# Filler matmuls added to the TensorEngine program to keep its clock up across idle stretches

A Trainium2 kernel in raw Bass, reviewed for correctness before it was run.

## The reference

~~~python
import math
import jax, jax.numpy as jnp
from jax import lax
import numpy as np
D_MODEL = 1024
BATCH = 1
SEQ = 256
DEPTH = 2
HEAD_DIM = 64
A_HEADS = D_MODEL // (4 * HEAD_DIM)
B_HEADS = D_MODEL // (2 * HEAD_DIM)
C_HEADS = D_MODEL // HEAD_DIM
A_QK = A_HEADS * 2 * HEAD_DIM
A_VW = A_HEADS * 2 * HEAD_DIM
B_W = B_HEADS * HEAD_DIM
C_W = C_HEADS * HEAD_DIM
EVEN_SPLITS = (A_QK, 2 * A_QK, 2 * A_QK + A_VW, 2 * A_QK + A_VW + B_W,
               2 * A_QK + A_VW + 2 * B_W, 2 * A_QK + A_VW + 3 * B_W)
EVEN_IN = 2 * A_QK + A_VW + 3 * B_W + B_HEADS
EVEN_OUT = A_VW + B_W
N_GROUPS = 4
N_EXPERTS = 8
TOP_K = 2
D_EXPERT = D_MODEL // 2
ROPE_THETA = 10000.0
Q_BLOCK = 128
RMS_EPS = 1e-6
FORGET_BIAS = 3.0
MAX_POS_OFFSET = 1024
kernel_name = 'hybrid_diff_fox_stickbreak_hmoe'
def rms_norm(x, g):
    xf = x.astype(jnp.float32)
    y = xf * lax.rsqrt(jnp.mean(xf * xf, axis=-1, keepdims=True) + RMS_EPS)
    return (y * g.astype(jnp.float32)).astype(x.dtype)
def rope(x, positions):
    d = x.shape[-1]
    half = d // 2
    inv = ROPE_THETA ** (-2.0 * jnp.arange(half, dtype=jnp.float32) / d)
    ang = positions.astype(jnp.float32)[..., None] * inv
    cos = jnp.cos(ang)[:, :, None, :]
    sin = jnp.sin(ang)[:, :, None, :]
    xf = x.astype(jnp.float32)
    x1, x2 = xf[..., :half], xf[..., half:]
    return jnp.concatenate([x1 * cos - x2 * sin, x2 * cos + x1 * sin], axis=-1).astype(x.dtype)
def causal_mask(i0, i1, strict):
    t = jnp.arange(i0, i1)[:, None]
    s = jnp.arange(i1)[None, :]
    return (t > s) if strict else (t >= s)
def sweep_query_blocks(block_fn, seq):
    return jnp.concatenate([block_fn(i0, i0 + Q_BLOCK) for i0 in range(0, seq, Q_BLOCK)], axis=1)
def diff_fox_mixer(h, positions, w_in, b_f, qn_a, kn_a, lam, subln_g, qn_b, kn_b, w_out, layer_idx):
    bsz, seq, _ = h.shape
    scale = HEAD_DIM ** -0.5
    proj = h @ w_in
    qa, ka, va, qb, kb, vb, fb = jnp.split(proj, list(EVEN_SPLITS), axis=-1)
    qa = rope(rms_norm(qa.reshape(bsz, seq, 2 * A_HEADS, HEAD_DIM), qn_a), positions)
    ka = rope(rms_norm(ka.reshape(bsz, seq, 2 * A_HEADS, HEAD_DIM), kn_a), positions)
    qa = qa.reshape(bsz, seq, A_HEADS, 2, HEAD_DIM)
    ka = ka.reshape(bsz, seq, A_HEADS, 2, HEAD_DIM)
    va = va.reshape(bsz, seq, A_HEADS, 2 * HEAD_DIM)
    lambda_init = 0.8 - 0.6 * math.exp(-0.3 * layer_idx)
    lam32 = lam.astype(jnp.float32)
    lam_full = (jnp.exp(jnp.sum(lam32[0] * lam32[1])) - jnp.exp(jnp.sum(lam32[2] * lam32[3]))
                + lambda_init)
    def diff_block(i0, i1):
        s = jnp.einsum('bqhcd,bkhcd->bhcqk', qa[:, i0:i1], ka[:, :i1]).astype(jnp.float32) * scale
        p = jax.nn.softmax(jnp.where(causal_mask(i0, i1, False), s, -jnp.inf), axis=-1)
        w = (p[:, :, 0] - lam_full * p[:, :, 1]).astype(va.dtype)
        return jnp.einsum('bhqk,bkhe->bqhe', w, va[:, :i1])
    o_a = sweep_query_blocks(diff_block, seq)
    o_a = rms_norm(o_a, subln_g) * (1.0 - lambda_init)
    qb = rms_norm(qb.reshape(bsz, seq, B_HEADS, HEAD_DIM), qn_b)
    kb = rms_norm(kb.reshape(bsz, seq, B_HEADS, HEAD_DIM), kn_b)
    vb = vb.reshape(bsz, seq, B_HEADS, HEAD_DIM)
    log_f = jax.nn.log_sigmoid((fb + b_f).astype(jnp.float32))
    cum_f = jnp.transpose(jnp.cumsum(log_f, axis=1), (0, 2, 1))
    def fox_block(i0, i1):
        s = (jnp.einsum('bqhd,bkhd->bhqk', qb[:, i0:i1], kb[:, :i1]).astype(jnp.float32) * scale
             + (cum_f[:, :, i0:i1, None] - cum_f[:, :, None, :i1]))
        p = jax.nn.softmax(jnp.where(causal_mask(i0, i1, False), s, -jnp.inf), axis=-1)
        return jnp.einsum('bhqk,bkhd->bqhd', p.astype(vb.dtype), vb[:, :i1])
    o_b = sweep_query_blocks(fox_block, seq)
    o = jnp.concatenate([o_a.reshape(bsz, seq, A_VW), o_b.reshape(bsz, seq, B_W)], axis=-1)
    return o @ w_out
def stick_breaking_mixer(h, w_in, w_out):
    bsz, seq, _ = h.shape
    scale = HEAD_DIM ** -0.5
    q, k, v = jnp.split(h @ w_in, 3, axis=-1)
    q = q.reshape(bsz, seq, C_HEADS, HEAD_DIM)
    k = k.reshape(bsz, seq, C_HEADS, HEAD_DIM)
    v = v.reshape(bsz, seq, C_HEADS, HEAD_DIM)
    def sb_block(i0, i1):
        z = jnp.einsum('bqhd,bkhd->bhqk', q[:, i0:i1], k[:, :i1]).astype(jnp.float32) * scale
        mask = causal_mask(i0, i1, True)
        log_beta = jax.nn.log_sigmoid(z)
        log_keep = jnp.where(mask, jax.nn.log_sigmoid(-z), 0.0)
        later = lax.cumsum(log_keep, axis=3, reverse=True) - log_keep
        a = jnp.where(mask, jnp.exp(log_beta + later), 0.0).astype(v.dtype)
        return jnp.einsum('bhqk,bkhd->bqhd', a, v[:, :i1])
    o = sweep_query_blocks(sb_block, seq)
    return o.reshape(bsz, seq, C_W) @ w_out
def hier_moe(h, w_gr, b_gr, w_er, b_er, w1, w3, w2):
    bsz, seq, d = h.shape
    hf = h.reshape(bsz * seq, d)
    g_prob = jax.nn.softmax((hf @ w_gr + b_gr).astype(jnp.float32), axis=-1)
    g_w, g_idx = lax.top_k(g_prob, 1)
    g_onehot = jax.nn.one_hot(g_idx[:, 0], N_GROUPS, dtype=jnp.float32)
    e_all = (jnp.einsum('nd,gde->nge', hf, w_er) + b_er).astype(jnp.float32)
    e_logits = jnp.einsum('nge,ng->ne', e_all, g_onehot)
    e_w, e_idx = lax.top_k(jax.nn.softmax(e_logits, axis=-1), TOP_K)
    e_w = e_w / jnp.sum(e_w, axis=-1, keepdims=True)
    within = jnp.einsum('nk,nke->ne', e_w, jax.nn.one_hot(e_idx, N_EXPERTS, dtype=jnp.float32))
    gate = ((g_onehot * g_w)[:, :, None] * within[:, None, :]).astype(h.dtype)
    y = jnp.zeros_like(hf)
    for g in range(N_GROUPS):
        hid = (jax.nn.silu(jnp.einsum('nd,edf->nef', hf, w1[g]))
               * jnp.einsum('nd,edf->nef', hf, w3[g]))
        y = y + jnp.einsum('nef,efd->nd', hid * gate[:, g, :, None], w2[g])
    return y.reshape(bsz, seq, d)
def setup_inputs(seed: int = 0) -> dict:
    key = jax.random.key(seed)
    ks = jax.random.split(key, 32)
    f32 = jnp.float32
    def nrm(k, shape, s):
        return jax.random.normal(k, shape, f32) * s
    n_even = (DEPTH + 1) // 2
    n_odd = DEPTH // 2
    D = D_MODEL
    positions = (jnp.arange(SEQ, dtype=jnp.int32)[None, :]
                 + jax.random.randint(ks[2], (BATCH, 1), 0, MAX_POS_OFFSET, dtype=jnp.int32))
    return {
        'x': nrm(ks[0], (BATCH, SEQ, D), 1.0),
        'c': nrm(ks[1], (BATCH, D), 1.0),
        'positions': positions,
        'mod_w': nrm(ks[3], (DEPTH, D, 6 * D), 0.5 * D ** -0.5),
        'mod_b': nrm(ks[4], (DEPTH, 6 * D), 0.02),
        'norm1_g': 1.0 + nrm(ks[5], (DEPTH, D), 0.02),
        'norm2_g': 1.0 + nrm(ks[6], (DEPTH, D), 0.02),
        'ev_w_in': nrm(ks[7], (n_even, D, EVEN_IN), D ** -0.5),
        'ev_b_f': FORGET_BIAS + nrm(ks[8], (n_even, B_HEADS), 0.5),
        'ev_qn_a': 1.0 + nrm(ks[9], (n_even, HEAD_DIM), 0.02),
        'ev_kn_a': 1.0 + nrm(ks[10], (n_even, HEAD_DIM), 0.02),
        'ev_lam': nrm(ks[11], (n_even, 4, HEAD_DIM), 0.1),
        'ev_subln_g': 1.0 + nrm(ks[12], (n_even, 2 * HEAD_DIM), 0.02),
        'ev_qn_b': 1.0 + nrm(ks[13], (n_even, HEAD_DIM), 0.02),
        'ev_kn_b': 1.0 + nrm(ks[14], (n_even, HEAD_DIM), 0.02),
        'ev_w_out': nrm(ks[15], (n_even, EVEN_OUT, D), EVEN_OUT ** -0.5),
        'od_w_in': nrm(ks[16], (n_odd, D, 3 * C_W), D ** -0.5),
        'od_w_out': nrm(ks[17], (n_odd, C_W, D), C_W ** -0.5),
        'moe_w_gr': nrm(ks[18], (DEPTH, D, N_GROUPS), D ** -0.5),
        'moe_b_gr': nrm(ks[19], (DEPTH, N_GROUPS), 0.01),
        'moe_w_er': nrm(ks[20], (DEPTH, N_GROUPS, D, N_EXPERTS), D ** -0.5),
        'moe_b_er': nrm(ks[21], (DEPTH, N_GROUPS, N_EXPERTS), 0.01),
        'moe_w1': nrm(ks[22], (DEPTH, N_GROUPS, N_EXPERTS, D, D_EXPERT), D ** -0.5),
        'moe_w3': nrm(ks[23], (DEPTH, N_GROUPS, N_EXPERTS, D, D_EXPERT), D ** -0.5),
        'moe_w2': nrm(ks[24], (DEPTH, N_GROUPS, N_EXPERTS, D_EXPERT, D), D_EXPERT ** -0.5),
    }
def reference(x, c, positions, mod_w, mod_b, norm1_g, norm2_g, ev_w_in, ev_b_f, ev_qn_a, ev_kn_a,
              ev_lam, ev_subln_g, ev_qn_b, ev_kn_b, ev_w_out, od_w_in, od_w_out, moe_w_gr, moe_b_gr,
              moe_w_er, moe_b_er, moe_w1, moe_w3, moe_w2):
    c_act = jax.nn.silu(c)
    for l in range(DEPTH):
        mod = c_act @ mod_w[l] + mod_b[l]
        shift1, scale1, gate1, shift2, scale2, gate2 = [m[:, None, :] for m in jnp.split(mod, 6, axis=-1)]
        h = rms_norm(x, norm1_g[l]) * (1.0 + scale1) + shift1
        if l % 2 == 0:
            e = l // 2
            mix = diff_fox_mixer(h, positions, ev_w_in[e], ev_b_f[e], ev_qn_a[e], ev_kn_a[e], ev_lam[e],
                                 ev_subln_g[e], ev_qn_b[e], ev_kn_b[e], ev_w_out[e], l)
        else:
            o = l // 2
            mix = stick_breaking_mixer(h, od_w_in[o], od_w_out[o])
        x = x + gate1 * mix
        h = rms_norm(x, norm2_g[l]) * (1.0 + scale2) + shift2
        x = x + gate2 * hier_moe(h, moe_w_gr[l], moe_b_gr[l], moe_w_er[l], moe_b_er[l],
                                 moe_w1[l], moe_w3[l], moe_w2[l])
    return x
_drawn_inputs = setup_inputs
def setup_inputs(seed=0):
    import zlib
    import numpy as np
    out = dict(_drawn_inputs(seed))
    spreads = {}
    factors = {'norm1_g': 6.726,
     'norm2_g': 3.399,
     'ev_qn_a': 8.0,
     'ev_kn_a': 8.0,
     'ev_lam': 2.701,
     'ev_subln_g': 8.0,
     'ev_qn_b': 8.0,
     'ev_kn_b': 8.0,
     'moe_b_gr': 8.0,
     'moe_b_er': 6.251}
    for name, (base, spread) in spreads.items():
        noise = np.random.default_rng([zlib.crc32(name.encode()), seed]).standard_normal(out[name].shape)
        drawn = base * np.exp(spread * noise) if base else spread * noise
        out[name] = __import__('jax').numpy.asarray(drawn.astype(out[name].dtype))
    for name, factor in factors.items():
        out[name] = (out[name] * factor).astype(out[name].dtype)
    return out
~~~

## The kernel before

This version passed the check below.

Parts that the change does not touch are left out, as marked.

~~~python
import math
from contextlib import ExitStack
import numpy as np
import concourse.bass as bass
from concourse import mybir
ALU = mybir.AluOpType
ACT = mybir.ActivationFunctionType
F32 = mybir.dt.float32
I32 = mybir.dt.int32
AX_X = mybir.AxisListType.X
P = 128
D = 1024
T = 256
TT = T // P
KC = D // P
DEPTH = 2
HD = 64
NHH = 16
GROUPS = 4
EXPERTS = 8
NE = GROUPS * EXPERTS
LOGITS = GROUPS + NE
FE = D // 2
FC = FE // P
SEATS = 32
ROUNDS = T // SEATS
QUADS = NE // 4
COL = 512
RING = 6
IN_UNITS = 6
OUT_UNITS = D // COL
FIRST, GATE1, SECOND, GATE2 = range(4)
MOD_ROWS = ((0, 1), (2,), (3, 4), (5,))
MOD_UNITS = (4, 2, 4, 2)
DENSE_ORDER = ([(FIRST, e) for e in range(4)] +
               [("in", 0), (GATE1, 0), ("in", 1), (GATE1, 1), ("in", 2), ("in", 3), ("in", 4), ("in", 5)] +
               [(SECOND, e) for e in range(4)] + [("out", 0), ("out", 1), (GATE2, 0), (GATE2, 1)])
DENSE_UNITS = len(DENSE_ORDER)
MOD_AT = [[DENSE_ORDER.index((g, e)) for e in range(MOD_UNITS[g])] for g in range(4)]
IN_AT = [DENSE_ORDER.index(("in", u)) for u in range(IN_UNITS)]
OUT_AT = [DENSE_ORDER.index(("out", u)) for u in range(OUT_UNITS)]
EARLY_ITEMS = TT * IN_UNITS // 2
LATE_PARTS = [{0: [(6, 0), (6, 1)], 1: [(7, 0), (7, 1)], 2: [(8, 0), (8, 1)], 3: [(9, 0), (9, 1)],
               4: [(10, 0)], 5: [(10, 1)], 6: [(11, 0)], 7: [(11, 1)]},
              {0: [(6, 0), (6, 1)], 1: [(7, 0)], 2: [(7, 1)], 3: [(8, 0), (8, 1)], 4: [(9, 0)], 5: [(9, 1)],
               6: [(10, 0)], 7: [(10, 1)], 8: [(11, 0)], 9: [(11, 1)]}]
def finished(l, step):
    return [i for i, part in LATE_PARTS[l].get(step, []) if part == 1]
EXPERT_SLOTS = RING + 2
PAIR_UNITS = 24
LAST_PAIR = QUADS // 2 - 1
ALONE = (6, 7)
LAST_UNITS = list(range(12)) + [u for u in range(12) if u not in ALONE]
LAG = (2, 3)
SECOND_AT = (8, 10)
LATE_LOADS_AT = 11
ALONE_AT = 15
APART_AT = (2, 7)
SECOND_PART_AT = (14, 14)
SECOND_COLS_AT = (15, 15)
PARTS = (1, 3, 4, 6)
HT_STEPS = 12
O_SQUARE_AT = 11
O_READY_AT = (13, 12)
O_TURN_AT = (14, 13)
O_OUT_AT = (15, 14)
QUAD_UNITS = 12
EXPERT_UNITS = QUAD_UNITS * QUADS
LAYER_UNITS = DENSE_UNITS + EXPERT_UNITS
ATT = P + T
SCALE = HD ** -0.5
EPS = 1e-6
FAR = -1e30
ROPE_THETA = 10000.0
TWO_PI_A = 6.28125
TWO_PI_B = 2.0 ** -10 + 2.0 ** -11 + 2.0 ** -12 + 2.0 ** -13 + 2.0 ** -14 + 2.0 ** -15 + 2.0 ** -16
TWO_PI_C = float(2 * math.pi - TWO_PI_A - TWO_PI_B)
ROUNDER = 1.5 * 2.0 ** 23
PI_BELOW = 3.1415925
EXP_AND_LN = "natural_log_exp_and_others"
def plan_slots():
    filled = [0] * EXPERT_SLOTS
    order = list(range(RING))
    dense, expert = [], []
    for l in range(DEPTH):
        units = []
        lead = min(l, 1)
        for u in range(DENSE_UNITS):
            slot = RING if u < lead else order[(u - lead) % RING]
            filled[slot] += 1
            units.append((slot, filled[slot]))
        dense.append(units)
        turn = (DENSE_UNITS - lead) % RING
        order = order[turn:] + order[:turn]
        cycle = order + [RING, RING + 1]
        expert.append((cycle, [filled[slot] for slot in cycle]))
        for i in range(EXPERT_UNITS - len(ALONE)):
            filled[cycle[i % EXPERT_SLOTS]] += 1
    return dense, expert
DENSE_AT, EXPERT_AT = plan_slots()
SPARE = T
def unit_at(i):
    return LAST_UNITS[i - PAIR_UNITS * LAST_PAIR] if i >= PAIR_UNITS * LAST_PAIR else i % QUAD_UNITS
def released(l, i):
    return l * LAYER_UNITS + DENSE_UNITS + i + 1 + (len(ALONE) if i >= EXPERT_UNITS - QUAD_UNITS + ALONE[0] else 0)
def expert_slot(l, i):
    return EXPERT_AT[l][0][i % EXPERT_SLOTS]
def expert_fill(l, i):
    return 16 * (EXPERT_AT[l][1][i % EXPERT_SLOTS] + i // EXPERT_SLOTS + 1)
PAIR_FILLS = 16 * PAIR_UNITS // EXPERT_SLOTS
class Chain:
    def __init__(self, eng, sem):
        self.eng, self.sem, self.n, self.more = eng, sem, 0, 0
    def link(self, ins):
        self.n += 1
        ins.then_inc(self.sem, 1)
        self.eng.wait_ge(self.sem, self.n + self.more)
class Machine:
    pass
def allocate(nc, ctx):
    m = Machine()
    def sb(name, shape, dt=F32):
        return ctx.enter_context(nc.sbuf_tensor(name, shape, dt))
    def sem(name):
        return ctx.enter_context(nc.semaphore(name))
    m.bank = [ctx.enter_context(nc.psum_tensor(f"bank{i}", [P, COL], F32)) for i in range(8)]
    m.ring = sb("ring", [P, RING, KC * COL])
    m.alone = sb("alone", [P, KC * COL])
    m.tokens = sb("tokens", [P, TT * D + KC * T])
    m.work = sb("work", [P, 8 * COL])
    m.att = sb("att", [P, 6 * ATT])
    m.slots = [m.ring[:, i, :] for i in range(RING)] + [m.work[:, :], m.tokens[:, :]]
    m.x = m.tokens[:, 0:TT * D].rearrange("p (t d) -> p t d", t=TT)
# ... lines 134 to 169 left out
    m.above = sb("above", [P, P])
    m.ones = sb("ones", [P, T])
    m.pick = sb("pick", [P, 2, P])
    m.hot = sb("hot", [P, 4])
# ... lines 174 to 222 left out
    names = """consts eps_ready gate_b_clear rows_ready c_act_done c_ready part_ready cols_made cols_ready row_made row_ready
        rstd_done h0_ready h1_ready hT_turned hT_dve hT_act
        proj_done proj_copied var8_ready rstd8_done qk_normed qk_turned qk_copied f_out f_abs f_exp f_ln f_ready cum_done cum_copied
        ang_ready trig_done lam_ready lam_exp
        scored sc_moved sc_ready prob_done w_ready p_turned pT_copied pv_done o_squared o_ready oT_turned oT_copied
        out_done out_moved x_added carry_ready sb_soft sb_arg sb_exp sb_masked
        x_placed routed r_arg_ready r_exp h_chunked sent_ready ranked over_ready y_ready y1_ready"""
# ... lines 230 to 247 left out
def expert_unit(m, a, l, quad, u, halves=False):
    which, rest = divmod(u, 4)
    w = a[("moe_w1", "moe_w3", "moe_w2")[which]][l]
    v = w.rearrange("g (s j) (p k) f -> (g s) p j (k f)", s=2, p=P)[bass.ds(quad, 1)]
    if which < 2 or not halves:
        v = v[:, :, rest:rest + 1, :]
    else:
# ... lines 255 to 354 left out
IN_ORDER = [[0, 1, 2, 3, 4, 5], [0, 2, 4, 1, 3, 5]]
def program_pool(pool, m):
# ... lines 357 to 360 left out
    pool.memset(m.eps[:, :], EPS).then_inc(m.s["eps_ready"], 1)
    pool.memset(m.ones[:, :], 1.0).then_inc(done, 1)
    pool.memset(m.gate_b[:, :], 0.0).then_inc(m.s["gate_b_clear"], 1)
    pool.memset(m.hot[:, :], 0.0).then_inc(step, 1)
# ... lines 365 to 392 left out
    for b in range(2):
        mask(m.head_row, [[-1, 8], [0, P]], 1, ALU.not_equal, 1.0, base=-64 * b).then_inc(
            step if b == 0 else m.s["rows_ready"], 1)
        pool.wait_ge(step, 13)
    pool.wait_ge(m.s["sc_moved"], NHH)
    pool.memset(m.carry[:, :], 1.0).then_inc(step, 1)
    pool.wait_ge(step, 14)
    for lo, base in ((0, -1), (P, P - 1), (2 * P, -1)):
        mask(m.carry[:, lo:lo + P], [[-1, P]], 1, ALU.is_gt, 0.0, base=base).then_inc(m.s["carry_ready"], 1)
    for hh in range(NHH):
        pool.wait_ge(m.s["sb_exp"], hh + 1)
        pool.tensor_tensor(m.pr[hh % 2][:, :], m.pr[hh % 2][:, :], m.strict[:, :], ALU.mult).then_inc(
            m.s["sb_masked"], 1)
CONSTS = 1 + HD // 2 + 3 + 4 + 2 + 4 + 2
def spread(ap, rows=P):
    return ap.partition_broadcast(rows)
def first_loads(act, m, a):
    act.dma_start(m.x[:, :, :], a["x"].rearrange("b (t p) d -> p (b t) d", p=P)).then_inc(m.got["x"], 16)
    load_mod_cols(act, m, a, 0, FIRST, m.got["mod_cols"])
def small_loads(act, m, a):
    got = m.got["small"]
    act.dma_start(m.pos_i[:, :], a["positions"].rearrange("b (t p) -> p (b t)", p=P),
                  allow_slow_non_contiguous=True).then_inc(got, 16)
    for i, n in enumerate(("ev_qn_a", "ev_kn_a", "ev_qn_b", "ev_kn_b")):
        act.dma_start(m.head_g[:, i, :], spread(a[n][0])).then_inc(got, 16)
    act.dma_start(m.sub_g[:, :], a["ev_subln_g"][0].rearrange("(p a) -> p a", a=1)).then_inc(got, 16)
    act.dma_start(m.lam_in[:, :, :], spread(a["ev_lam"][0])).then_inc(got, 16)
    act.dma_start(m.f_b[:, :], spread(a["ev_b_f"][0])).then_inc(got, 16)
    w_in = a["ev_w_in"][0].rearrange("(p k) n -> p k n", k=KC)
    act.dma_start(m.f_w[:, :, :], w_in[:, :, IN_UNITS * COL:IN_UNITS * COL + 8]).then_inc(got, 16)
def router_loads(eng, m, a):
    for l in range(DEPTH):
        eng.dma_start(m.r_w[:, l, :, 0:GROUPS],
                      a["moe_w_gr"][l].rearrange("(p k) g -> p k g", k=KC)).then_inc(m.got["router"], 16)
        for g in range(GROUPS):
            lo = GROUPS + EXPERTS * g
            eng.dma_start(m.r_w[:, l, :, lo:lo + EXPERTS],
                          a["moe_w_er"][l, g].rearrange("(p k) e -> p k e", k=KC)).then_inc(m.got["router"], 16)
        eng.dma_start(m.r_b[0:1, l, 0:GROUPS], a["moe_b_gr"][l:l + 1, :]).then_inc(m.got["router"], 16)
        eng.dma_start(m.r_b[0:1, l, GROUPS:GROUPS + NE],
                      a["moe_b_er"][l:l + 1].rearrange("a g e -> a (g e)")).then_inc(m.got["router"], 16)
def load_gate_b(eng, m, a, l):
    for i in range(4):
        row = (2, 5)[i // 2]
        eng.dma_start(m.gate_b[32 * i:32 * i + 1, :],
                      a["mod_b"][l:l + 1, row * D + i % 2 * COL:row * D + (i % 2 + 1) * COL]).then_inc(
            m.got["gate_b"], 16)
def load_mod_cols(eng, m, a, l, group, got):
    lo, second = MOD_ROWS[group][0], int(group == SECOND)
    b = a["mod_b"][l].rearrange("(r p k) -> p r k", r=6, k=KC)
    eng.dma_start(m.mod_b[:, l, lo:lo + 2, :], b[:, lo:lo + 2, :]).then_inc(got, 16)
    g = a["norm2_g" if second else "norm1_g"][l].rearrange("(p k) -> p k", k=KC)
    eng.dma_start(m.norm_g[:, second, l, :], g).then_inc(got, 16)
LATE_COLS = ((0, SECOND), (1, FIRST), (1, SECOND))
GATE_B_LOADS = 4
SMALL_LOADS = 9
ROUTER_LOADS = DEPTH * (GROUPS + 3)
def program_tensor(pe, m):
    s, bank = m.s, m.bank
    def full(l, u):
        slot, count = DENSE_AT[l][u]
        pe.wait_ge(m.ring_full[slot], 16 * count)
        return slot
    def mod_products(l, group, e):
        slot = full(l, MOD_AT[group][e])
        if group == SECOND and e == 0:
            pe.wait_ge(s["proj_copied"], TT * IN_UNITS * (l + 1))
        if group == GATE2 and e == 0:
            pe.wait_ge(s["cols_ready"], 2 * l + 2)
        out, rows = bank[mod_bank(group)], KC // MOD_UNITS[group]
        w = (slot_rows if rows == 2 else slot_tall)(m, slot)
        for k in range(rows * e, rows * e + rows):
            for i in range(8 // rows):
                j, first, end = (i, k == 0, k == KC - 1) if rows == 2 else (2 * (k % 2) + i, k < 2, k >= KC - 2)
                last = pe.matmul(out[32 * j:32 * j + 32, :], m.c_wide[:, k, :],
                                 w[:, k - rows * e, i * COL:(i + 1) * COL],
                                 start=first, stop=end, skip_group_check=True, tile_position=(0, 32 * j))
        last.then_inc(m.ring_used, 1)
    def mod_cols(l, group):
        pe.wait_ge(s["part_ready"], PARTS[-1] * l + PARTS[group])
        b = bank[cols_bank(group)]
        for k in range(KC):
            for half in range(2):
                last = pe.matmul(b[64 * half:64 * half + 64, 2 * k:2 * k + 2], m.part[:, 64 * k:64 * k + 64],
                                 m.hot[:, half:4:2], start=True, stop=True, skip_group_check=True,
                                 tile_position=(0, 64 * half))
        last.then_inc(s["cols_made"], 1)
    def mod_row(l, group, half):
        pe.wait_ge(s["part_ready"], PARTS[-1] * l + PARTS[group])
        if group == GATE1 and half == 1:
            pe.wait_ge(s["row_ready"], 4 * l + 1)
        pe.matmul(bank[row_bank(group, half)][:, :], m.pick[:, half, :], m.part[:, :],
                  start=True, stop=True).then_inc(s["row_made"], 1)
    def turn_tokens(n):
        for t in range(TT):
            pe.wait_ge(s["h1_ready" if t else "h0_ready"], n + 1)
            for k in range(KC):
                last = pe.transpose(turned_at(bank, n, k, t), m.h[:, t, k:D:KC], m.ident[:, :])
            last.then_inc(s["hT_turned"], 1)
    def products(b, t, w, ks, cols=COL):
        for k in ks:
            last = pe.matmul(bank[b][:, 0:cols], m.hT[:, k, t * P:(t + 1) * P], w[:, k, :],
                             start=(k == 0), stop=(k == KC - 1))
        return last
    def forget_gates():
        pe.wait_ge(m.got["small"], 16 * SMALL_LOADS)
        for t in range(TT):
            for k in range(KC):
                last = pe.matmul(bank[7][:, 8 * t:8 * t + 8], m.hT[:, k, t * P:(t + 1) * P], m.f_w[:, k, :],
                                 start=(k == 0), stop=(k == KC - 1))
        last.then_inc(s["f_out"], 1)
    def forget_sums():
        pe.wait_ge(s["f_ready"], 2)
        f0, f1 = m.log_f[:, 0, :], m.log_f[:, 1, :]
        pe.matmul(bank[7][:, 16:24], m.upper[:, :], f0, start=True, stop=True)
        pe.matmul(bank[7][:, 24:32], m.ones[:, 0:P], f0, start=True, stop=False)
        pe.matmul(bank[7][:, 24:32], m.upper[:, :], f1, start=False, stop=True)
        f0, f1 = m.log_f2[:, 0, :], m.log_f2[:, 1, :]
        pe.matmul(bank[7][:, 128:256], f0, m.upper[:, :], start=True, stop=True)
        pe.matmul(bank[7][:, 256:384], f0, m.ones[:, 0:P], start=True, stop=False)
        pe.matmul(bank[7][:, 256:384], f1, m.upper[:, :], start=False, stop=True).then_inc(s["cum_done"], 1)
    def project_item(l, i, parts=(0, 1)):
        u, half = divmod(i, 2)
        slot = DENSE_AT[l][IN_AT[u]][0]
        done = TT * IN_UNITS * l
        if 0 in parts:
            full(l, IN_AT[u])
            if i >= EARLY_ITEMS + 2:
                pe.wait_ge(s["proj_copied"], done + i - 1)
            elif i >= 4:
                pe.wait_ge(s["proj_copied"], done + i - 3)
        w = slot_wide(m, slot)
        if l == 1 and u % 3 < 2:
            for c in parts:
                lo = (2 * half + c) * P
                for k in range(KC):
                    last = pe.matmul(bank[proj_bank(i)][:, c * T:(c + 1) * T], w[:, k, lo:lo + P], m.hT[:, k, :],
                                     start=(k == 0), stop=(k == KC - 1))
        else:
            last = products(proj_bank(i), half, w, range(4 * parts[0], 4 * parts[-1] + 4))
        if 1 in parts:
            last.then_inc(s["proj_done"] if half == 0 else m.ring_used, 1)
    def turn_qk(j):
        pe.wait_ge(s["qk_normed"], j + 1)
        if j >= 4:
            pe.wait_ge(s["qk_copied"], j)
        elif j >= 2:
            pe.wait_ge(s["qk_copied"], j - 1)
        for c in range(4):
            last = pe.transpose(bank[turn_bank(j)][:, c * P:(c + 1) * P], m.normed[j % 2][:, c * P:(c + 1) * P],
                                m.ident[:, :])
        last.then_inc(s["qk_turned"], 1)
    def project_early(l):
        for i in range(EARLY_ITEMS):
            project_item(l, i)
            if l == 0 and i == 0:
                forget_gates()
# ... lines 550 to 553 left out
            if i in (1, 3):
                mod_products(l, GATE1, i // 2)
    def scores(l, hh):
        c, a = hh % 8 // 2, 2 * (hh // 8)
        fox = l == 0 and hh >= 8
        if hh == 0:
            pe.wait_ge(s["proj_copied"], TT * IN_UNITS * l + EARLY_ITEMS)
            if l == 0:
                pe.wait_ge(s["qk_copied"], 4)
        if hh == 8:
            pe.wait_ge(s["proj_copied"], TT * IN_UNITS * l + EARLY_ITEMS + 4)
            if l == 0:
                pe.wait_ge(s["qk_copied"], 8)
                pe.wait_ge(s["cum_copied"], 2)
                pe.wait_ge(s["rows_ready"], 2)
        if hh >= 2:
            pe.wait_ge(s["sc_moved"] if l == 0 else s["sb_arg"], hh)
        last = {}
        for t, lo, n in ((0, 0, P), (1, P, T)):
            for half in range(2):
                rows = slice(64 * half, 64 * half + 64)
                last[half] = pe.matmul(bank[half][:, lo:lo + n], m.qk[rows, a, c, t * P:(t + 1) * P],
                                       m.qk[rows, a + 1, c, 0:n], start=True, stop=not fox, skip_group_check=True)
            for half in range(2 if fox else 0):
                rows = slice(64 * half, 64 * half + 64)
                last[half] = pe.matmul(bank[half][:, lo:lo + n], m.head_row[rows, hh - 8 + half, :],
                                       m.cum_k[rows, 0:n], start=False, stop=True, skip_group_check=True)
        for half in range(2):
            last[half].then_inc(s["scored"], 1)
    def turn_weights(l, w, src, n):
        if w >= 1:
            pe.wait_ge(s["pT_copied"], n)
        else:
            pe.wait_ge(s["row_ready"], 4 * l + 2)
        for i in range(3):
            last = pe.transpose(bank[2][:, i * P:(i + 1) * P], src[:, i * P:(i + 1) * P], m.ident[:, :])
        last.then_inc(s["p_turned"], 1)
    def mix_values(l, w, n):
        pe.wait_ge(s["pT_copied"], n + 1)
        if l == 0 and w < 4:
            out, wide = w * 2 * HD, 2 * HD
        else:
            out, wide = ((w - 4) * HD + COL if l == 0 else w * HD), HD
        half, lo = divmod(out, COL)
        if l == 0 and w == 0:
            pe.wait_ge(s["cum_copied"], 2)
        if half == 1 and lo == 0:
            pe.wait_ge(s["proj_copied"], TT * IN_UNITS * (l + 1))
        pT = m.pT[w % 2]
        o0, o1 = (bank[o_bank(half, t)][:, lo:lo + wide] for t in range(TT))
        v0, v1 = (m.v[:, t, out:out + wide] for t in range(TT))
        pe.matmul(o0, pT[:, 0:P], v0, start=True, stop=True, skip_group_check=True)
        pe.matmul(o1, pT[:, P:2 * P], v0, start=True, stop=False, skip_group_check=True)
        pe.matmul(o1, pT[:, 2 * P:3 * P], v1, start=False, stop=True, skip_group_check=True).then_inc(
            s["pv_done"], 1)
    def turn_half(l, half):
        for t in range(TT):
            pe.wait_ge(s["o_ready"], 2 * TT * l + TT * half + t + 1)
            o = m.normed[t][:, :] if l == 0 and half == 0 else m.h[:, t, half * COL:(half + 1) * COL]
            for c in range(4):
                last = pe.transpose(bank[o_bank(half, t)][:, c * P:(c + 1) * P], o[:, c * P:(c + 1) * P],
                                    m.ident[:, :])
            last.then_inc(s["oT_turned"], 1)
    def project_out(l, half, i):
        t, u = divmod(i, OUT_UNITS)
        slot = full(l, OUT_AT[half])
        pe.wait_ge(s["oT_copied"], 2 * TT * l + TT * half + (TT if i else 1))
        if half == 0 and i >= 2:
            pe.wait_ge(s["out_moved"], 8 * l + i - 1)
        if half == 1 and i < 2:
            pe.wait_ge(s["out_moved"], 8 * l + 3 + i)
        w = slot_tall(m, slot)
        for k in range(4):
            last = pe.matmul(bank[out_bank(half, i)][:, :], m.hT[:, 4 * half + k, t * P:(t + 1) * P],
                             w[:, k, u * COL:(u + 1) * COL], start=(k == 0), stop=(k == 3))
        last.then_inc(s["out_done"] if i < 3 else m.ring_used, 1)
    def attend(l):
        for step in range(NHH + LAG[l] + 1):
            if step < NHH and step % 2 == 0:
                scores(l, step)
            hh = step - LAG[l]
            w = weights_of(l, hh)
            if w is not None:
                n = 12 * l + w
                if l == 1:
                    pe.wait_ge(s["sb_masked"], w + 1)
                elif w < 4:
                    pe.wait_ge(s["w_ready"], 2 * (w + 1))
                else:
                    pe.wait_ge(s["prob_done"], 2 * (hh + 1))
                turn_weights(l, w, m.pr[0 if l == 0 and w < 4 else hh % 2], n)
            w = weights_of(l, hh - 1)
            if w is not None:
                mix_values(l, w, 12 * l + w)
            for i, part in LATE_PARTS[l].get(step, []):
                project_item(l, i, (part,))
            if step < 2:
                mod_row(l, GATE1, step)
            if SECOND_AT[l] <= step < SECOND_AT[l] + 4:
                mod_products(l, SECOND, step - SECOND_AT[l])
            if step == SECOND_COLS_AT[l]:
                mod_cols(l, SECOND)
            if l == 0 and 2 <= step < 6:
                turn_qk(step + 2)
            if step == O_TURN_AT[l]:
                turn_half(l, 0)
            if O_OUT_AT[l] <= step < O_OUT_AT[l] + 4:
                project_out(l, 0, step - O_OUT_AT[l])
        turn_half(l, 1)
        for i in range(4):
            project_out(l, 1, i)
    def route(l):
        mod_row(l, GATE2, 0)
        pe.wait_ge(m.got["router"], 16 * ROUTER_LOADS)
        for t in range(TT):
            for done in ("hT_act", "hT_dve"):
                pe.wait_ge(s[done], HT_STEPS * l + 4 * (t + 2))
            b = bank[0][:, LOGITS * t:LOGITS * (t + 1)]
            for k in range(KC):
                pe.matmul(b, m.hT[:, k, t * P:(t + 1) * P], m.r_w[:, l, k, :], start=(k == 0), stop=False)
            last = pe.matmul(b, m.ones[0:1, 0:P], m.r_b[0:1, l, :], start=False, stop=True)
        last.then_inc(s["routed"], 1)
        mod_row(l, GATE2, 1)
        for b in range(4, 8):
            half, t = divmod(b - 4, 2)
            last = pe.matmul(bank[b][:, :], m.ident[:, :], m.x[:, t, half * COL:(half + 1) * COL],
                             start=True, stop=False, skip_group_check=True)
        last.then_inc(s["x_placed"], 1)
        pe.wait_ge(s["sent_ready"], l + 1)
        pe.matmul(bank[1][:, 0:2 * NE], m.above[:, :], m.sent[:, :, :], start=True, stop=False, skip_group_check=True)
        pe.matmul(bank[1][:, NE:2 * NE], m.ones[:, 0:P], m.sent[:, 0, :], start=False, stop=True,
                  skip_group_check=True).then_inc(s["ranked"], 1)
        pe.matmul(bank[0][:, 3 * P:3 * P + NE], m.ones[:, 0:P], m.sent[:, 0, :], start=True, stop=False,
                  skip_group_check=True)
        pe.matmul(bank[0][:, 3 * P:3 * P + NE], m.ones[:, 0:P], m.sent[:, 1, :], start=False, stop=True,
                  skip_group_check=True).then_inc(s["ranked"], 1)
    def quad_of_experts(e, n, seats_made, weights, landed, used, halves=False, end=None):
        pe.wait_ge(e["sel_made"], seats_made)
        for k in range(KC):
            for t in range(TT):
                last = pe.matmul(bank[2 + k // 4][:, (k % 4) * P:(k % 4 + 1) * P],
                                 m.h[:, t, k * P:(k + 1) * P], m.sel[:, t, :],
                                 start=(t == 0), stop=(t == TT - 1), skip_group_check=True)
            if k % 4 == 3:
                last.then_inc(e["gathered"], 1)
        for which in range(2):
            for j in range(4):
                landed(4 * which + j)
            for k in range(KC):
                if which == 0 and k % 4 == 0:
                    pe.wait_ge(e["seated_act" if k else "seated_dve"], 4 * n + 4)
                for j in range(4):
                    last = pe.matmul(bank[which][32 * j:32 * j + 32, :], m.seated[:, k, 32 * j:32 * j + 32],
                                     weights(4 * which + j, k * FE),
                                     start=(k == 0), stop=(k == KC - 1),
                                     skip_group_check=True, tile_position=(0, 32 * j))
                    if k == KC - 1:
                        last.then_inc(used, 1)
        pe.wait_ge(e["gate_made"], n + 1)
        for t in range(TT):
            pe.transpose(bank[3][:, t * P:(t + 1) * P], m.sel_gate[:, t, :], m.ident[:, :])
        pe.wait_ge(e["hid_ready"], n + 1)
        for c in range(FC):
            last = pe.transpose(bank[2][:, c * P:(c + 1) * P], m.hid[:, c:FE:FC], m.ident[:, :])
        last.then_inc(e["turned"], 1)
        pe.wait_ge(e["turned_copied"], 2 * n + 2)
        for c in range(FC):
            if halves and c % 2 == 0:
                landed(8 + c)
                landed(9 + c)
            elif c == 0:
                for j in range(4):
                    landed(8 + j)
            for half in range(2):
                for j in range(4):
                    if halves:
                        w = weights(8 + c // 2 * 2 + j // 2, j % 2 * 2 * D + c % 2 * D + half * COL)
                    else:
                        w = weights(8 + j, c * D + half * COL)
                    last = pe.matmul(bank[half][32 * j:32 * j + 32, :], m.hidT[:, c, 32 * j:32 * j + 32], w,
                                     start=(c == 0), stop=(c == FC - 1),
                                     skip_group_check=True, tile_position=(0, 32 * j))
                    if half == 1 and (c % 2 and j % 2 if halves else c == FC - 1):
                        last.then_inc(used, 1)
        for half in range(2):
            pe.wait_ge(e["y_copied"], 2 * n + half + 1)
            for t in range(TT):
                last = pe.matmul(bank[4 + 2 * half + t][:, :], m.back[:, t, :], m.y_seat[:, half * COL:(half + 1) * COL],
                                 start=False, stop=end is not None, skip_group_check=True)
            if end is not None:
                last.then_inc(end, 1)
    def experts(l):
        e = m.moe[l, "first"]
        pe.wait_ge(s["row_ready"], 4 * (l + 1))
        pe.wait_ge(s["h_chunked"], TT * (l + 1))
        def two_quads(d, last):
            for par in range(2):
                quad, final = 2 * d + par, last and par == 1
                def place(u):
                    return QUAD_UNITS * par + u - (len(ALONE) if final and u > ALONE[1] else 0)
                def weights(u, lo):
                    if final and u == ALONE[0]:
                        return m.alone[:, lo:lo + COL]
                    if final and u == ALONE[1]:
                        return m.apart[lo // (2 * D)][:, lo % (2 * D):lo % (2 * D) + COL]
                    return m.slots[expert_slot(l, place(u))][:, lo:lo + COL]
                def landed(u):
                    if not (final and u in ALONE):
                        i = place(u)
                        pe.wait_ge(m.ring_full[expert_slot(l, i)], expert_fill(l, i) + PAIR_FILLS * d)
                    elif u == ALONE[0]:
                        pe.wait_ge(m.alone_full, 16 * (l + 1))
                    else:
                        for j in range(2):
                            pe.wait_ge(m.apart_full[j], 16 * (l + 1))
                quad_of_experts(e, quad, quad + 1, weights, landed, m.ring_used, final,
                                m.moe[l, "end"] if final else None)
        with pe.Fori(0, LAST_PAIR) as d:
            two_quads(d, False)
        further_rounds(l)
        two_quads(LAST_PAIR, True)
    def further_rounds(l):
        e = m.moe[l, "more"]
        pe.wait_ge(s["over_ready"], l + 1)
        with pe.If(pe.value_load(m.over_i[0:1, 1:2]) > 0):
            with pe.Fori(1, ROUNDS) as r:
                with pe.Fori(0, QUADS) as quad:
                    n = (r - 1) * QUADS + quad
                    def weights(u, lo):
                        return m.slots[u % RING][:, lo:lo + COL]
                    def landed(u):
                        pe.wait_ge(e[f"full{u % RING}"], 32 * n + (16 if u < RING else 32))
                    quad_of_experts(e, n, (r - 1) * (QUADS + 1) + quad + 1, weights, landed, e["used"])
            pe.wait_ge(e["sel_made"], (ROUNDS - 1) * (QUADS + 1) + 1)
    pe.wait_ge(s["consts"], CONSTS)
    pe.wait_ge(s["c_ready"], 1)
    for l in range(DEPTH):
        for e in range(3):
            mod_products(l, FIRST, e)
        turn_tokens(2 * l)
        mod_products(l, FIRST, 3)
        mod_cols(l, FIRST)
        for done in ("hT_act", "hT_dve"):
            pe.wait_ge(s[done], HT_STEPS * l + 4)
        project_early(l)
        attend(l)
        for e in range(2):
            mod_products(l, GATE2, e)
        turn_tokens(2 * l + 1)
        route(l)
        experts(l)
def proj_bank(i):
    return (0, 1, 3, 4)[i % 4] if i < EARLY_ITEMS else 3 + i % 2
def turn_bank(j):
    return 5 + j % 2 if j < 4 else 5
def o_bank(half, t):
    return 6 + t if half == 0 else 4 + t
def out_bank(half, i):
    return 6 + i % 2 if half == 0 or i < 2 else i - 2
def mod_bank(group):
    return (0, 2, 3, 3)[group]
def cols_bank(group):
    return 1 if group == FIRST else 3
def row_bank(group, half):
    return 2 if group == GATE1 else 2 + half
def weights_of(l, hh):
    if not 0 <= hh < NHH:
        return None
    if l == 1:
        return hh
    return hh - 4 if hh >= 8 else hh // 2 if hh % 2 else None
def by_part(ap):
    return ap.rearrange("a (q k) -> a q k", k=KC)
def by_chunk(ap):
    return ap.rearrange("a (k q) -> a q k", k=KC)
def turned_pieces(m, n, ks):
    if n % 2 == 0:
        return [(m.hT[:, k, :], k, None) for k in ks]
    return [(m.hT[:, k, t * P:(t + 1) * P], k, t) for t in range(TT) for k in ks]
def turned_at(bank, n, k, t):
    if n % 2 == 0:
        lo = k % 2 * T
        return bank[4 + k // 2][:, lo:lo + T] if t is None else bank[4 + k // 2][:, lo + t * P:lo + (t + 1) * P]
    lo = k % 4 * P
    return bank[4 + 2 * t + k // 4][:, lo:lo + P]
def wait_item(eng, m, done, count, g, t):
    if t == 0:
        eng.wait_ge(done, count + 1)
    else:
        eng.wait_ge(m.ring_used, g + 1)
def program_scalar(act, m, a):
    s, bank = m.s, m.bank
    chain = Chain(act, m.act_step)
    def fn(out, in_, f, **kw):
        return act.activation(out, in_, f, **kw)
    def inverse_root(x, out, n):
        chain.link(fn(out, x, ACT.Ln, scale=1.0 / n, bias=m.eps[:, 0:1]))
        return fn(out, out, ACT.Exp, scale=-0.5)
    def norm(n):
        for t in range(TT):
            if n:
                act.wait_ge(s["x_added"], TT * (n - 1) + t + 1)
            else:
                act.wait_ge(m.got["x"], 16)
            chain.link(fn(m.h[:, t, :], m.x[:, t, :], ACT.Square, accum_out=m.sq_sum[:, t:t + 1]))
            root = inverse_root(m.sq_sum[:, t:t + 1], m.rstd[:, t:t + 1], D)
            if t == 0:
                root.then_inc(s["rstd_done"], 1)
            else:
                chain.link(root)
        fn(m.h[:, 1, :], m.x[:, 1, :], ACT.Copy, scale=m.rstd[:, 1:2]).then_inc(s["h1_ready"], 1)
    def chunk_rows(l):
        act.wait_ge(s["hT_turned"], TT * (2 * l + 2))
        for t in range(TT):
            fn(by_chunk(m.h[:, t, :]), by_part(m.x[:, t, :]), ACT.Copy, scale=m.rstd[:, t:t + 1]).then_inc(
                s["h_chunked"], 1)
    def modulate(n):
        act.wait_ge(s["cols_ready"], n + 1)
        for out, k, t in turned_pieces(m, n, range(4)):
            act.wait_ge(s["hT_turned"], TT * n + (TT if t is None else t + 1))
            fn(out, turned_at(bank, n, k, t), ACT.Identity, scale=m.scale[:, k:k + 1],
# ... lines 875 to 928 left out
    def copy_weights(l, step):
# ... lines 930 to 934 left out
        if w >= 2:
            act.wait_ge(s["pv_done"], n - 1)
        act.copy(m.pT[w % 2][:, :], bank[2][:, 0:ATT]).then_inc(s["pT_copied"], 1)
    def square_heads():
        act.wait_ge(s["pv_done"], 4)
# ... lines 940 to 1427 left out
_INS = ['x', 'c', 'positions', 'mod_w', 'mod_b', 'norm1_g', 'norm2_g', 'ev_w_in', 'ev_b_f', 'ev_qn_a', 'ev_kn_a',
        'ev_lam', 'ev_subln_g', 'ev_qn_b', 'ev_kn_b', 'ev_w_out', 'od_w_in', 'od_w_out', 'moe_w_gr', 'moe_b_gr',
        'moe_w_er', 'moe_b_er', 'moe_w1', 'moe_w3', 'moe_w2']
_OUTS = [((1, T, D), 'float32')]
def kernel(**inputs):
# ... lines 1433 to 1438 left out
    for name in _INS:
        arr = _np.ascontiguousarray(inputs[name])
        arrays[f"in_{name}_dram"] = arr
        args[name] = nc.dram_tensor(f"in_{name}_dram", arr.shape, _mybir.dt.from_np(arr.dtype),
                                    kind="ExternalInput").ap()
    shape, dtype = _OUTS[0]
    out = nc.dram_tensor("out_0_dram", shape, _mybir.dt.from_np(_np.dtype(dtype)), kind="ExternalOutput").ap()
# ... lines 1446 to 1449 left out
~~~

## The change

The TensorEngine drops to half clock after a few microseconds without matmuls, so the change adds `keep_clock(b, n)`, which issues `n` throwaway products of `m.ones` with itself into a PSUM bank nobody needs at that moment. It is called at kernel start, between the first modulation products of a layer, around `mod_cols`, at one step of each layer's attention pipeline, and before the second half of the last quad's `w2` products. The results are never read. The following real matmuls should then run at the full clock.

~~~diff
--- before.py
+++ after.py
@@ -51,8 +51,9 @@
 LAST_PAIR = QUADS // 2 - 1
 ALONE = (6, 7)
 LAST_UNITS = list(range(12)) + [u for u in range(12) if u not in ALONE]
 LAG = (2, 3)
+IDLE_STEP = (14, 10)
 SECOND_AT = (8, 10)
 LATE_LOADS_AT = 11
 ALONE_AT = 15
 APART_AT = (2, 7)
@@ -467,8 +468,11 @@
                 last = pe.matmul(out[32 * j:32 * j + 32, :], m.c_wide[:, k, :],
                                  w[:, k - rows * e, i * COL:(i + 1) * COL],
                                  start=first, stop=end, skip_group_check=True, tile_position=(0, 32 * j))
         last.then_inc(m.ring_used, 1)
+    def keep_clock(b, n):
+        for i in range(n):
+            pe.matmul(bank[b][:, 0:T], m.ones[:, 0:P], m.ones[:, :], start=True, stop=True, skip_group_check=True)
     def mod_cols(l, group):
         pe.wait_ge(s["part_ready"], PARTS[-1] * l + PARTS[group])
         b = bank[cols_bank(group)]
         for k in range(KC):
@@ -628,12 +632,17 @@
                              w[:, k, u * COL:(u + 1) * COL], start=(k == 0), stop=(k == 3))
         last.then_inc(s["out_done"] if i < 3 else m.ring_used, 1)
     def attend(l):
         for step in range(NHH + LAG[l] + 1):
+            if l == 1 and step == IDLE_STEP[1]:
+                keep_clock(2, 4)
             if step < NHH and step % 2 == 0:
                 scores(l, step)
             hh = step - LAG[l]
             w = weights_of(l, hh)
+            if l == 0 and step == IDLE_STEP[0]:
+                pe.wait_ge(s["pT_copied"], w)
+                keep_clock(2, 3)
             if w is not None:
                 n = 12 * l + w
                 if l == 1:
                     pe.wait_ge(s["sb_masked"], w + 1)
@@ -718,8 +727,10 @@
         last.then_inc(e["turned"], 1)
         pe.wait_ge(e["turned_copied"], 2 * n + 2)
         for c in range(FC):
             if halves and c % 2 == 0:
+                if c:
+                    keep_clock(3, 9)
                 landed(8 + c)
                 landed(9 + c)
             elif c == 0:
                 for j in range(4):
@@ -785,15 +796,20 @@
                         pe.wait_ge(e[f"full{u % RING}"], 32 * n + (16 if u < RING else 32))
                     quad_of_experts(e, n, (r - 1) * (QUADS + 1) + quad + 1, weights, landed, e["used"])
             pe.wait_ge(e["sel_made"], (ROUNDS - 1) * (QUADS + 1) + 1)
     pe.wait_ge(s["consts"], CONSTS)
+    keep_clock(2, 4)
     pe.wait_ge(s["c_ready"], 1)
     for l in range(DEPTH):
         for e in range(3):
             mod_products(l, FIRST, e)
+            if e == 1 or l == 0 and e == 0:
+                keep_clock(2, 3 + e)
         turn_tokens(2 * l)
         mod_products(l, FIRST, 3)
+        keep_clock(2, 1)
         mod_cols(l, FIRST)
+        keep_clock(2, 5)
         for done in ("hT_act", "hT_dve"):
             pe.wait_ge(s[done], HT_STEPS * l + 4)
         project_early(l)
         attend(l)
~~~

## The check

The check is the build for the chip, then a run in the instruction-level simulator with its race detector on. The run must end, and the outputs must be finite and agree with the reference within bounds. The ways it can end:

A. it passes
B. a data race: two accesses to the same memory (SBUF, PSUM or DRAM) that nothing orders, a PSUM bank conflict among them
C. a semaphore race: a wait that different increments can meet, or an increment or clear that is not ordered with a wait and can change what the wait sees
D. deadlock or hang: instructions wait on each other for ever, whether the build finds the cycle, the simulator stops, or the run times out
E. NaN or inf turns up in an output or on the way
F. wrong values: finite, but they differ from the reference by more than the check allows
G. a read of memory that was never written or still holds another tile's data, or an access out of bounds
H. the build refuses the kernel: no space, an operand or instruction that the hardware rules do not allow, or a check of the builder such as low-precision accumulation
I. the chip stops the program with an error

## The review, before the run

Each `keep_clock` call writes columns 0 to 255 of a bank on all 128 partitions with `start=True`. It increments and waits on nothing. No semaphore count changes, so the question at each site is who last read that bank and whether TensorE has already waited for that reader.

**Operand.** `m.ones` is [P, T] and set by a Pool memset. The first call sits after `pe.wait_ge(s["consts"], CONSTS)`. The slices [128, 128] and [128, 256] are legal, and the output fits one bank. Safe.

**Start of kernel and FIRST products, bank 2.** FIRST products go to bank 0, `mod_cols` to bank 1 and `turn_tokens` to banks 4 to 7. In layer 0 nobody has read bank 2 yet.

In layer 1 its last readers are layer 0's expert copies. TensorE passed `pe.wait_ge(e["turned_copied"], 2 * n + 2)` and then `y_copied` in the last quad. The GATE2 row in bank 2 was covered by `row_ready` at the top of `experts`. Safe.

GATE1 products later take bank 2 on the same engine and start with fresh groups on all four column tiles. Safe.

**Last quad, `keep_clock(3, 9)` at c = 2.** Bank 3 held gathered tokens and then the `sel_gate` transposes. The wait for `turned_copied` at 2n+2 stands before the loop over `c`, and the running products use banks 0 and 1. The next gather already relied on that wait. Safe.

**Layer 0 attention, step 14.** Here hh = 12 and w = 8. The added `pe.wait_ge(s["pT_copied"], w)` waits for 8, so the copies of weights 0 to 7 are finished. Weight 8 is only transposed into bank 2 afterwards. Safe.

**Layer 1 attention, step 10.** This is the place that deserves the least trust. `keep_clock(2, 4)` stands at the top of the step, before `scores` and before `turn_weights`, with no wait. Bank 2 is the staging bank for transposed weights: `turn_weights` writes `bank[2][:, i * P:(i + 1) * P]`, and ScalarE reads it with `act.copy(m.pT[w % 2][:, :], bank[2][:, 0:ATT])`.

LAG[1] is 3, so step 9 has hh = 6 and n = 18:
- TensorE waits for `sb_masked` 7, and `turn_weights` for `pT_copied` 18, which covers the copies up to weight 5. It then transposes weight 6 into bank 2 and raises `p_turned`.
- `mix_values` for weight 5 (n = 17) waits for `pT_copied` 18, a value already met.
- `LATE_PARTS[1][9]` is `[(11, 1)]`. With part 0 absent, `project_item` performs no wait.
- `SECOND_AT[1]` is 10, `O_TURN_AT[1]` is 13, and `mod_row` runs only for step < 2. Nothing else in step 9 waits.

TensorE therefore enters step 10 having seen `pT_copied` only to 18. The copy of weight 6 is what raises it to 19. The first wait for 19 is in `turn_weights` for weight 7, after `keep_clock`; the `sb_arg` wait in `scores` also comes after it.

So four matmuls write columns 0 to 255 of bank 2 while ScalarE's read of columns 0 to 383 is unordered against them. The remaining half of projection item 11 puts some matmuls in between and may give the copy time to finish, but no semaphore says so. If the copy is late, two of the three transposed blocks of head 6 become the constant 128.

The Trainium skill's PSUM page says a TensorE write and a ScalarE read of one bank and quadrant must be guarded by a semaphore, and that the chip reports a collision instead of stalling. Layer 0 has the wait; layer 1 would need `pT_copied` at 19 before the filler.

**Deadlock, build, NaN.** The only added wait (8, in layer 0) is one `turn_weights` makes anyway in that step. Nothing new is allocated, and the filler values are finite.

Chances: A 8%, B 85%, C 1%, D 1%, E 0.5%, F 3%, G 0.5%, H 0.5%, I 0.5%.

Forecast: B.

## The result

The version failed with a data race.

~~~text
PsumBankConflict: PSUM bank conflict (core 0): Activation READ(bank2) and the earlier PE WRITE(bank2) both use PSUM bank 2, partitions 0-31, and nothing orders them: the earlier instruction is PE instruction #1827 and engine Activation is only synchronized with PE instructions through #1817. Two engines may not access one 2048-byte PSUM bank within the same 32-partition quadrant at the same time, reads included and whether or not their bytes overlap (here partitions 0-127 on PE and 0-127 on Activation): the bank is one single-ported RAM per partition and the hardware does not arbitrate. On trn2 the NEFF runs to completion and NRT reports TRAINIUM_NC_ERROR_TYPE_PSUM_COLLISION (NRT_EXEC_COMPLETED_WITH_ERR, code 1004), a colliding read can return corrupted data and a colliding Activation or DVE write is mostly dropped; measured for every pairing of a PE write, an Activation read or write and a DVE read or write in one block, clean across quadrants and across banks. Order the two with a semaphore wait, or put them on different banks. (neuron-cc's scheduler fences such pairs, in a pass concourse does not run; Tile serializes the accesses to each PSUM bank.)
Prior Instruction I-2820 :  PE Matmult out=[dt.float32@bank2_set:[[512, 128], [1, 256]]] in=[dt.float32@ones_set:[[256, 128], [1, 256]], dt.float32@ones_set:[[256, 128], [1, 128]]] start_tensor_calc=True stop_tensor_calc=True tile_size=(128, 128) tile_position=(0, 0) 
Current Instruction I-4495 : ACT TensorCopy wait:S[pv_done]>=17 out=[dt.float32@att_set+1536:[[2304, 128], [1, 384]]] in=[dt.float32@bank2_set:[[512, 128], [1, 384]]]  update:S[pT_copied]++1
~~~

## The repair

A later version passed the same check. Against the failing version:

~~~diff
--- before.py
+++ after.py
@@ -628,18 +628,19 @@
             pe.wait_ge(s["out_moved"], 8 * l + 3 + i)
         w = slot_tall(m, slot)
         for k in range(4):
             last = pe.matmul(bank[out_bank(half, i)][:, :], m.hT[:, 4 * half + k, t * P:(t + 1) * P],
                              w[:, k, u * COL:(u + 1) * COL], start=(k == 0), stop=(k == 3))
         last.then_inc(s["out_done"] if i < 3 else m.ring_used, 1)
     def attend(l):
         for step in range(NHH + LAG[l] + 1):
             if l == 1 and step == IDLE_STEP[1]:
+                pe.wait_ge(s["pT_copied"], 12 + step - LAG[l])
                 keep_clock(2, 4)
             if step < NHH and step % 2 == 0:
                 scores(l, step)
             hh = step - LAG[l]
             w = weights_of(l, hh)
             if l == 0 and step == IDLE_STEP[0]:
                 pe.wait_ge(s["pT_copied"], w)
                 keep_clock(2, 3)
             if w is not None:
~~~

## Why

The fault is the unguarded pair added at the top of a step in `attend`: `if l == 1 and step == IDLE_STEP[1]:` followed by `keep_clock(2, 4)`. Nothing shows bank 2 to be free there. It can still hold transposed weights that ScalarE has yet to copy out.

**Which copy it is.** The tool names an Activation TensorCopy that reads 384 columns of bank 2, waits for `S[pv_done]>=17` and increments `pT_copied`. That is `act.copy(m.pT[w % 2][:, :], bank[2][:, 0:ATT])` behind `act.wait_ge(s["pv_done"], n - 1)`, so n is 18. With `n = 12 * l + w`, this is layer 1, w = 6. When it ends, it raises `pT_copied` from 18 to 19.

**Order on TensorE.**
- `LAG[1]` is 3, so step 9 has hh = 6. `turn_weights` waits for `pT_copied` 18, transposes weight 6 into bank 2 and raises `p_turned`.
- `mix_values` for weight 5 has n = 17 and waits for `pT_copied` 18, which is already met.
- `LATE_PARTS[1][9]` is `[(11, 1)]`. Without part 0, `project_item` waits for nothing.
- Step 10 opens with four filler matmuls into columns 0 to 255 of bank 2.

TensorE has seen only 18, so nothing makes it wait for the copy that produces 19. The first wait for 19 is in `turn_weights` for weight 7, later in the same step.

From ScalarE's side, the copy is ordered after the transposes but not after the filler. This fits the message: Activation "is only synchronized with PE instructions through #1817", while the conflicting write is #1827. That write takes `ones` for both inputs and has 256 columns, which is the shape `keep_clock` issues. The tool reports it as the earlier access, so in the simulated run the filler was not held off until the copy.

**The repair.** It is one line, `pe.wait_ge(s["pT_copied"], 12 + step - LAG[l])`, placed before the filler. At step 10 it waits for 12 + 10 - 3 = 19, the count that the copy of weight 6 delivers. The filler can then start only after ScalarE's read has finished. The next user of bank 2 is TensorE itself, with the transposes of weight 7, and those made the same wait already.

This is a cure: it adds the missing edge between reader and writer. The printed waits show no deadlock from it. The copy needs the transposes of weight 6 (step 9) and `pv_done` 17, raised by `mix_values` for n = 16 (step 8), both earlier in TensorE's program. What else ScalarE does before that copy stands in lines left out; the later version passed.

The repair touches none of the other `keep_clock` calls, and they stayed as they were in the passing version. The layer 0 call at step 14 already had `pe.wait_ge(s["pT_copied"], w)`.

**Not settled.** Which values the copy got is not shown, because the check stopped at the conflict. The wait now stands ahead of `scores` for step 10; whether that costs the time the filler was meant to save is not run.

## On a chip

Yes, it can do harm: the Trainium skill's PSUM page says a TensorE write and a ScalarE read of one bank and quadrant at the same time raise `PSUM_COLLISION`, and the colliding read mostly gets wrong data. By the code, a filler that lands before the copy without overlapping it also does damage, since it replaces the first two of the three 128-column blocks of head 6 with the constant 128. Whether the two meet in a given chip run depends on timing that is not shown.

## The review in hindsight

The review was right in letter, place and mechanism. The deciding step was to write down the last `pT_copied` value TensorE had seen on entering step 10: "TensorE therefore enters step 10 having seen `pT_copied` only to 18. The copy of weight 6 is what raises it to 19." It got there by checking every call in step 9 for a wait, including that `project_item` with part 1 alone performs none.

The tool's `S[pv_done]>=17` confirms n = 18, the copy the review named. The review also stated the missing value, `pT_copied` at 19, and the repair waits for exactly that. The comparison with the guarded layer 0 call pointed the same way.

## What to carry to other kernels

When throwaway work is added that writes a PSUM bank, treat it as a full writer: find the last access to the bank, read or write, on each other engine and the semaphore value raised when it is done. Then check that the writing engine has waited for each such value before the new instruction in program order; a wait later in the same step does not help. Check too that no accumulation group is open in that bank and that the next access from another engine is ordered after the filler. Where the same filler is placed at several sites, work out the count at each one, because a guard at one site says nothing about accesses to the bank that another engine makes after the ones it waits for.
